# A change to a kernel

A Trainium2 kernel in Tile. Each change is traced through the code before it is run; then its result is given, and at the end why.

## The inputs

From the reference program:

~~~python
D_MODEL = 1024
BATCH = 1
SEQ = 1024
DEPTH = 1
EXPAND = 2
D_MIX = EXPAND * D_MODEL
RET_WIDTH = D_MIX // 2
MLA_WIDTH = D_MIX - RET_WIDTH
RET_V_DIM = 128
RET_QK_DIM = 64
RET_HEADS = RET_WIDTH // RET_V_DIM
MLA_V = 128
MLA_NOPE = 64
MLA_ROPE = 32
MLA_HEADS = MLA_WIDTH // MLA_V
Q_LORA = 384
KV_LORA = 256
CHUNK = 128
Q_BLOCK = 128
ROPE_BASE = 10000.0
EPS = 1e-6
SPLIT_SIZES = (
    RET_HEADS * RET_QK_DIM,
    RET_HEADS * RET_QK_DIM,
    RET_WIDTH,
    RET_WIDTH,
    Q_LORA,
    KV_LORA,
    MLA_ROPE,
    MLA_WIDTH,
)
D_IN = sum(SPLIT_SIZES)
kernel_name = "hybrid_retention_mla_block"
_drawn_inputs = setup_inputs
def setup_inputs(seed: int = 0) -> dict:
    key = jax.random.key(seed)
    ks = jax.random.split(key, 24)
    f32 = jnp.float32
    def nrm(k, shape, scale):
        return jax.random.normal(k, shape, f32) * scale
    def gain(k, shape):
        return 1.0 + 0.02 * jax.random.normal(k, shape, f32)
    x = jax.random.normal(ks[0], (BATCH, SEQ, D_MODEL), f32)
    c = jax.random.normal(ks[1], (BATCH, D_MODEL), f32)
    offsets = jax.random.randint(ks[2], (BATCH, 1), 0, 4096, dtype=jnp.int32)
    positions = jnp.arange(SEQ, dtype=jnp.int32)[None, :] + offsets
    heads = np.arange(RET_HEADS, dtype=np.float32)
    base_logit = jnp.asarray(np.log(2.0 ** (5.0 + heads) - 1.0), f32)
    return {
        "x": x,
        "c": c,
        "positions": positions,
        "norm_w": gain(ks[3], (D_MODEL,)),
        "w_ada": nrm(ks[4], (D_MODEL, 3 * D_MODEL), 0.2 * D_MODEL ** -0.5),
        "b_ada": nrm(ks[5], (3 * D_MODEL,), 0.02),
        "w_in": nrm(ks[6], (D_MODEL, D_IN), D_MODEL ** -0.5),
        "ret_decay_logit_fwd": base_logit + 0.1 * jax.random.normal(ks[7], (RET_HEADS,), f32),
        "ret_decay_logit_bwd": base_logit + 0.1 * jax.random.normal(ks[8], (RET_HEADS,), f32),
        "ret_gn_w": gain(ks[9], (RET_HEADS, RET_V_DIM)),
        "q_norm_w": gain(ks[10], (Q_LORA,)),
        "w_uq": nrm(ks[11], (Q_LORA, MLA_HEADS * (MLA_NOPE + MLA_ROPE)), Q_LORA ** -0.5),
        "kv_norm_w": gain(ks[12], (KV_LORA,)),
        "w_ukv": nrm(ks[13], (KV_LORA, MLA_HEADS * (MLA_NOPE + MLA_V)), KV_LORA ** -0.5),
        "qn_nope_w": gain(ks[14], (MLA_NOPE,)),
        "qn_rope_w": gain(ks[15], (MLA_ROPE,)),
        "kn_nope_w": gain(ks[16], (MLA_NOPE,)),
        "kn_rope_w": gain(ks[17], (MLA_ROPE,)),
        "mla_out_norm_w": gain(ks[18], (MLA_WIDTH,)),
        "w_out": nrm(ks[19], (D_MIX, D_MODEL), D_MIX ** -0.5),
    }
def setup_inputs(seed=0):
    import zlib
    import numpy as np
    out = dict(_drawn_inputs(seed))
    spreads = {}
    factors = {'norm_w': 8.0,
     'b_ada': 3.923,
     'ret_gn_w': 8.0,
     'q_norm_w': 8.0,
     'kv_norm_w': 8.0,
     'qn_nope_w': 8.0,
     'qn_rope_w': 8.0,
     'kn_nope_w': 8.0,
     'kn_rope_w': 8.0,
     'mla_out_norm_w': 8.0}
    for name, (base, spread) in spreads.items():
        noise = np.random.default_rng([zlib.crc32(name.encode()), seed]).standard_normal(out[name].shape)
        drawn = base * np.exp(spread * noise) if base else spread * noise
        out[name] = __import__('jax').numpy.asarray(drawn.astype(out[name].dtype))
    for name, factor in factors.items():
        out[name] = (out[name] * factor).astype(out[name].dtype)
    return out
~~~

## The kernel

This version passes the check below. Parts that the changes do not touch are left out, as marked.

~~~python
from contextlib import ExitStack
import numpy as np
import concourse.bass as bass
import concourse.tile as tile
from concourse import mybir
from concourse.masks import make_identity
F32 = mybir.dt.float32
F32R = mybir.dt.float32r
I32 = mybir.dt.int32
AF = mybir.ActivationFunctionType
ALU = mybir.AluOpType
AX = mybir.AxisListType
PSUM = bass.MemoryType.PSUM
DRAM = bass.MemoryType.DRAM
P = 128
D = 1024
S = 1024
KT = D // P
NT = S // P
H = 8
QL = 384
KL = 256
EPS = 1e-6
MAGIC = 12582912.0
def body(tc, I, O):
    nc = tc.nc
    V, A, G, T, SY = nc.vector, nc.scalar, nc.gpsimd, nc.tensor, nc.sync
    top = ExitStack()
    const = top.enter_context(tc.tile_pool(name="const", bufs=1))
    dram = top.enter_context(tc.tile_pool(name="dram", bufs=1, space=DRAM))
    def ctile(name, cols, dt=F32):
        return const.tile([P, cols], dt, name=name, tag=name)
    sm_in = ctile("small", SMALL_N)
    SY.dma_start(out=sm_in, in_=I["small"])
    pos_i = ctile("pos", NT, I32)
    A.dma_start(out=pos_i, in_=I["pos"])
    (c_sb, nw, bada, lgt, gnw, qnw, kvnw, qk96, rw, monw, rowc, invf, rel) = (
        sm_in[:, o:o + n] for o, n in SMALL.values())
    rel = rel.rearrange("p (a b) -> p a b", a=3)
    ident = ctile("ident", P)
    make_identity(nc, ident)
    ones = ctile("ones", 1)
    V.memset(ones, 1.0)
    neghalf = ctile("neghalf", 24)
    V.memset(neghalf, -0.5)
    epst = ctile("epst", 24)
    V.memset(epst, EPS)
    def rstd(out, ms, n):
        e = const.tile([P, 24], F32, name="rs_e", tag="rs_e", bufs=3)
        G.tensor_tensor(out=e[:, :n], in0=ms, in1=epst[:, :n], op=ALU.add)
        G.tensor_tensor(out=out, in0=e[:, :n], in1=neghalf[:, :n], op=ALU.pow)
    def mm3(out, lh, ll, rh, rl, first, last, **kw):
        T.matmul(out, lh, rh, start=first, stop=False, **kw)
        T.matmul(out, lh, rl, start=False, stop=False, **kw)
        T.matmul(out, ll, rh, start=False, stop=last, **kw)
    p_lat = None
    s_h = ExitStack()
    s_ring = ExitStack()
    p_h = s_h.enter_context(tc.tile_pool(name="ph", bufs=1, side="left", reuse_waits="tile"))
    p_ring = s_ring.enter_context(tc.tile_pool(name="ring", bufs=7, side="right", reuse_waits="tile"))
    def split(raw, shape, tag_h="wh", tag_l="wl", pool=None, eng=G):
        pool = pool or p_ring
        n = raw.shape[1]
        hi = pool.tile([P, n], F32R, name=tag_h, tag=tag_h)
        lo = pool.tile([P, n], F32R, name=tag_l, tag=tag_l)
        A.copy(out=hi, in_=raw)
        eng.tensor_tensor(out=lo, in0=raw, in1=hi, op=ALU.subtract)
        return hi.rearrange(*shape[0], **shape[1]), lo.rearrange(*shape[0], **shape[1])
    def wpage(src, n, k, pool=None, tag="wr", bufs=2):
        raw = (pool or p_ring).tile([P, n], F32, name="wr", tag=tag, bufs=bufs)
        SY.dma_start(out=raw, in_=src)
        return split(raw, (("p (k n) -> p k n",), {"k": k}))
    ps1 = ExitStack()
    pp = ps1.enter_context(tc.tile_pool(name="ps1", bufs=1, space=PSUM, reuse_waits="tile"))
    def acc(n=512):
        return pp.tile([P, n], F32, name="acc", tag="acc", bufs=NACC)
    def sm(n=512):
        return pp.tile([P, n], F32, name="sm", tag="sm", bufs=8 - NACC)
    hh = [p_h.tile([P, S], F32R, name=f"hh{k}", tag=f"hh{k}") for k in range(KT)]
    hl = [p_h.tile([P, S], F32R, name=f"hl{k}", tag=f"hl{k}") for k in range(KT)]
    modg = ctile("modg", KT)
    s_w = [None] * KT
    ts_ = lambda t: slice(t * P, (t + 1) * P)
    rts = ExitStack()
    p_rc = rts.enter_context(tc.tile_pool(name="rc", bufs=1, side="left", reuse_waits="tile"))
    st = ExitStack()
    p_st = st.enter_context(tc.tile_pool(name="start", bufs=1, side="left", reuse_waits="tile"))
    sc_col = ctile("sc_col", KT)
    A.activation(sc_col, c_sb, AF.Silu)
    sc = p_ring.tile([P, D], F32, name="sc", tag="wh")
    def bcast_row(dst, r):
        for half in range(2):
            ps = sm()
            for q in range(4):
                t = half * 4 + q
                T.matmul(ps[:, ts_(q)], r[:, t:t + 1].broadcast_to([P, P]), ident, start=True, stop=True)
            A.copy(out=dst[:, half * 512:(half + 1) * 512], in_=ps)
    bcast_row(sc, sc_col)
    xn = p_st.tile([P, KT, S], F32, name="xn", tag="xn")
    r_x = ctile("r_x", NT)
    msq = ctile("msq", NT)
    def wa_tile(f, pool, tag, bufs):
        wa = pool.tile([P, D], F32, name="wa", tag=tag, bufs=bufs)
        SY.dma_start(out=wa, in_=I["w_ada"][f])
        return wa
    ld = {}
    def load(*what):
        for kind, n in what:
            src = {"s": I["w_ada"][KT + n], "b": I["w_ada"][n], "x": I["x"][ts_(n)], "w": I["w_ret"][0][n % 4]}[kind]
            if kind == "w":
                t_ = p_ring.tile([P, D], F32, name="wr", tag="wr", bufs=2)
            elif kind == "x" and n in WLX:
                t_ = p_ring.tile([P, D], F32, name="xl", tag="wl")
            else:
                t_ = p_st.tile([P, D], F32, name="x", tag="xw", bufs=XW)
            SY.dma_start(out=t_, in_=src)
            ld[kind, n] = t_
    def x_tile(t, bank):
# ... lines 119 to 125 left out
        V.tensor_scalar(out=msq[:, t:t + 1], in0=msq[:, t:t + 1], scalar1=1.0 / D, scalar2=EPS, op0=ALU.mult, op1=ALU.add)
        G.tensor_tensor(out=r_x[:, t:t + 1], in0=msq[:, t:t + 1], in1=neghalf[:, 0:1], op=ALU.pow)
        V.tensor_scalar(out=x_, in0=x_, scalar1=r_x[:, t:t + 1], scalar2=None, op0=ALU.mult)
        for z in range(2):
            ps = bank()
            for q in range(4):
                T.transpose(ps[:, ts_(q)], x_[:, ts_(4 * z + q)], ident)
            dst, src = xn[:, 4 * z:4 * z + 4, ts_(t)], ps.rearrange("p (a b) -> p a b", a=4)
            if z == 0:
# ... lines 135 to 139 left out
    V.scalar_tensor_tensor(out=c1, in0=bada[:, KT:2 * KT], scalar=1.0, in1=nw, op0=ALU.add, op1=ALU.mult)
    def modulation(k):
        mp = p_st.tile([P, 2], F32, name="mp", tag="mp", bufs=3)
        for i, kind in enumerate("sb"):
            wa = ld[kind, k]
            V.scalar_tensor_tensor(out=wa, in0=wa, scalar=1.0, in1=sc, op0=ALU.mult, op1=ALU.mult,
                                   accum_out=mp[:, i:i + 1])
        b1 = p_st.tile([P, 2], F32, name="b1", tag="b1", bufs=3)
        V.scalar_tensor_tensor(out=b1[:, 0:1], in0=mp[:, 0:1], scalar=nw[:, k:k + 1], in1=c1[:, k:k + 1],
                               op0=ALU.mult, op1=ALU.add)
        V.tensor_tensor(out=b1[:, 1:2], in0=mp[:, 1:2], in1=bada[:, k:k + 1], op=ALU.add)
        b1s[k] = b1
    def features(k, half):
        sl = slice(half * 512, half * 512 + 512)
        A.activation(xn[:, k, sl], xn[:, k, sl], AF.Identity, bias=b1s[k][:, 1:2], scale=b1s[k][:, 0:1])
        i0 = A.copy(out=hh[k][:, sl], in_=xn[:, k, sl])
        V.tensor_tensor(out=hl[k][:, sl], in0=xn[:, k, sl], in1=hh[k][:, sl], op=ALU.subtract)
        return i0
    w0, acc0 = [], []
    def w_page(j):
        w0.append(split(ld["w", j], (("p (k n) -> p k n",), {"k": 2}), eng=V))
    def products(k, lo, hi):
        wh, wl = w0[k // 2]
        for t in range(lo, hi):
            mm3(acc0[t], hh[k][:, ts_(t)], hl[k][:, ts_(t)], wh[:, k % 2], wl[:, k % 2], k == 0, k == KT - 1)
    rtmp = p_ring.tile([P, 4, NT, 32], F32, name="rtmp", tag="wh")
    load(*(("x", t) for t in range(4)), ("s", 0), ("b", 0), ("w", 0), *(("x", t) for t in range(4, 8)))
# ... lines 167 to 174 left out
    for t in range(4, 8):
        x_tile(t, sm)
    acc0 += [sm() for _ in range(4)]
    for k in range(KT):
        if k:
            modulation(k)
        if k % 2 == 0 and k + 2 < KT:
            load(("w", k // 2 + 1))
        if 3 <= k + 2 < KT:
            load(("s", k + 2), ("b", k + 2))
        if k and k % 2 == 0:
            w_page(k // 2)
        for half in range(2):
# ... lines 188 to 194 left out
    V.scalar_tensor_tensor(out=lt[0], in0=lgt, scalar=-1.0, in1=lgt, op0=ALU.mult, op1=ALU.max)
    A.activation(lt[1], lt[0], AF.Exp, scale=-1.0)
    V.tensor_scalar(out=lt[2], in0=lt[1], scalar1=2.0, scalar2=None, op0=ALU.add)
    V.reciprocal(out=lt[2], in_=lt[2])
    V.tensor_tensor(out=lt[1], in0=lt[1], in1=lt[2], op=ALU.mult)
    V.tensor_tensor(out=lt[2], in0=lt[1], in1=lt[1], op=ALU.mult)
    V.memset(lt[3], 1.0 / 17.0)
    for m in (15, 13, 11, 9, 7, 5, 3, 1):
        V.tensor_tensor(out=lt[3], in0=lt[3], in1=lt[2], op=ALU.mult)
        V.tensor_scalar(out=lt[3], in0=lt[3], scalar1=1.0 / m, scalar2=None, op0=ALU.add)
    V.tensor_tensor(out=lt[3], in0=lt[3], in1=lt[1], op=ALU.mult)
    V.tensor_scalar(out=lt[4], in0=lgt, scalar1=0.0, scalar2=None, op0=ALU.min)
    V.scalar_tensor_tensor(out=lg, in0=lt[3], scalar=-2.0, in1=lt[4], op0=ALU.mult, op1=ALU.add)
    lgs = ctile("lgs", H)
    V.tensor_copy(out=lgs[0:64], in_=lg[0:64, 0:8])
    V.tensor_copy(out=lgs[64:128], in_=lg[64:128, 8:16])
    gch = ctile("gch", H)
    A.activation(gch, lgs, AF.Exp, scale=128.0)
    kfac = const.tile([P, H, 2], F32, name="kfac", tag="kfac")
    A.activation(kfac[:, :, 0], lg[:, 0:8], AF.Exp, scale=rowc[:, 0:1])
    A.activation(kfac[:, :, 1], lg[:, 8:16], AF.Exp, scale=rowc[:, 1:2])
    V.tensor_scalar(out=kfac, in0=kfac, scalar1=0.125, scalar2=None, op0=ALU.mult)
    qfac = p_rc.tile([P, H, P], F32, name="qfac", tag="qfac")
    mask = p_rc.tile([P, H, P], F32, name="mask", tag="mask")
    after = ExitStack()
    after.enter_context(tc.issue_after(x_last.ins))
    for h in range(H):
        A.activation(qfac[:, h], rel[:, 2], AF.Exp, scale=lgs[:, h:h + 1])
        mt = p_st.tile([P, P], F32, name="mt", tag="mt", bufs=2)
        m2 = p_st.tile([P, P], F32, name="m2", tag="m2", bufs=1)
        V.tensor_scalar(out=m2, in0=rel[:, 1], scalar1=lg[:, 8 + h:9 + h], scalar2=None, op0=ALU.mult)
        V.scalar_tensor_tensor(out=mt, in0=rel[:, 0], scalar=lg[:, h:h + 1], in1=m2, op0=ALU.mult, op1=ALU.add)
        A.activation(mask[:, h], mt, AF.Exp)
    after.close()
    V.tensor_scalar(out=mask, in0=mask, scalar1=0.125, scalar2=None, op0=ALU.mult)
    Cr = const.tile([P, NT, 32], F32, name="Cr", tag="Cr")
    Sr = const.tile([P, NT, 32], F32, name="Sr", tag="Sr")
    posf = ctile("posf", NT)
    V.tensor_copy(out=posf, in_=pos_i)
    ang, nn, nh, yy = (rtmp[:, j] for j in range(4))
    V.tensor_tensor(out=ang, in0=invf.unsqueeze(1).broadcast_to([P, NT, 32]),
                    in1=posf.unsqueeze(2).broadcast_to([P, NT, 32]), op=ALU.mult)
    def rnd(out, in_, scale, magic):
        V.tensor_scalar(out=out, in0=in_, scalar1=scale, scalar2=magic, op0=ALU.mult, op1=ALU.add)
        V.tensor_scalar(out=out, in0=out, scalar1=-magic, scalar2=None, op0=ALU.add)
    def axpy(n, cst):
        V.scalar_tensor_tensor(out=yy, in0=n, scalar=-cst, in1=yy, op0=ALU.mult, op1=ALU.add)
    rnd(nn, ang, float(np.float32(1 / (2 * np.pi))), MAGIC)
    rnd(nh, nn, 1.0, MAGIC * 4096.0)
    V.tensor_tensor(out=nn, in0=nn, in1=nh, op=ALU.subtract)
    rest, parts = TWO_PI, []
    for bits in (9, 21, 33):
        cst = np.floor(rest * 2.0 ** bits) / 2.0 ** bits
        parts.append(float(cst))
        rest -= cst
    parts.append(float(np.float32(rest)))
    V.tensor_copy(out=yy, in_=ang)
    for cst in parts:
# ... lines 253 to 258 left out
    V.tensor_scalar(out=yy, in0=yy, scalar1=PI_IN, scalar2=-PI_IN, op0=ALU.min, op1=ALU.max)
    after = tc.issue_after(x_last.ins)
    after.__enter__()
    A.activation(Sr, yy, AF.Sin)
    V.scalar_tensor_tensor(out=nn, in0=yy, scalar=-1.0, in1=yy, op0=ALU.mult, op1=ALU.max)
    V.tensor_scalar(out=nn, in0=nn, scalar1=-1.0, scalar2=HALF_PI, op0=ALU.mult, op1=ALU.add)
    A.activation(Cr, nn, AF.Sin)
    after.__exit__(None, None, None)
    st.close()
    p_ret = rts.enter_context(tc.tile_pool(name="ret", bufs=1, side="left", reuse_waits="tile"))
    retD = dram.tile([H, P, S], F32, name="retD")
    mgD = dram.tile([H, P, S], F32, name="mgD")
    rbuf = [p_ret.tile([P, 8, 64], F32, name=f"rb{i}", tag=f"rb{i}") for i in range(2)]
    qz = [[p_ret.tile([P, 2, P], F32R, name=f"qz{n}{i}", tag=f"qz{n}{i}") for n in "hl"] for i in range(2)]
    for z_ in qz:
        for b_ in z_:
            G.memset(b_.bitcast(F32), 0.0)
    for g in range(4):
        w = w0 if g == 0 else [wpage(I["w_ret"][g][j], 1024, 2) for j in range(4)]
        vv = []
        ST = p_ret.tile([P, NT, 2, P], F32, name="ST", tag="ST")
        sT = [None] * NT
        qdT = [None] * NT
        for t in range(NT):
            if g == 0 and t < NB0:
                ps = acc0[t]
            else:
                ps = acc()
                for k in range(KT):
                    wh, wl = w[k // 2]
                    mm3(ps, hh[k][:, ts_(t)], hl[k][:, ts_(t)], wh[:, k % 2], wl[:, k % 2], k == 0, k == KT - 1)
            v_ = p_ret.tile([P, 2, P], F32, name="v", tag="v", bufs=9)
            A.copy(out=v_.rearrange("p h d -> p (h d)"), in_=ps[:, 256:512])
            vv.append(v_)
            xq = ps[:, 0:256]
            if g == 0 and NACC <= t < NB0:
                xq = p_ret.tile([P, 256], F32, name="xq", tag="o", bufs=5)
                A.copy(out=xq, in_=ps[:, 0:256])
            xq = xq.rearrange("p (a d) -> p a d", d=32)
            t1 = p_ret.tile([P, 4, 2, 32], F32, name="t1", tag="t1", bufs=2)
            t2 = p_ret.tile([P, 4, 2, 32], F32, name="t2", tag="t2", bufs=2)
            V.tensor_tensor(out=t1.rearrange("p a b d -> p (a b) d"), in0=xq,
                            in1=Cr[:, t:t + 1].broadcast_to([P, 8, 32]), op=ALU.mult)
            V.tensor_tensor(out=t2.rearrange("p a b d -> p (a b) d"), in0=xq,
                            in1=Sr[:, t:t + 1].broadcast_to([P, 8, 32]), op=ALU.mult)
            r_ = rbuf[t % 2]
            rv = r_.rearrange("p (a z) d -> p a z d", z=2)[:, :, 0].rearrange("p a (b d) -> p a b d", b=2)
            G.tensor_tensor(out=rv[:, :, 0], in0=t1[:, :, 0], in1=t2[:, :, 1], op=ALU.subtract)
            G.tensor_tensor(out=rv[:, :, 1], in0=t1[:, :, 1], in1=t2[:, :, 0], op=ALU.add)
            V.tensor_copy(out=r_[:, 1:6:2], in_=r_[:, 0:5:2])
            kd = p_ret.tile([P, 2, 2, 64], F32, name="kd", tag="kd", bufs=2)
            V.tensor_tensor(out=kd, in0=r_[:, 4:7:2].unsqueeze(2).broadcast_to([P, 2, 2, 64]),
                            in1=kfac[:, 2 * g:2 * g + 2].unsqueeze(3).broadcast_to([P, 2, 2, 64]), op=ALU.mult)
            tp = sm(384)
            for h in range(2):
                T.transpose(tp[:, ts_(h)], r_[:, 2 * h:2 * h + 2].rearrange("p a b -> p (a b)"), ident)
            T.transpose(tp[:, ts_(2)], r_[:, 5:7].rearrange("p a b -> p (a b)"), ident)
            qdT_ = p_ret.tile([P, 2, P], F32, name="qdT", tag="qdT", bufs=8)
            V.tensor_tensor(out=qdT_, in0=tp[:, 0:256].rearrange("p (a b) -> p a b", a=2),
                            in1=qfac[:, 2 * g:2 * g + 2], op=ALU.mult)
            kTh, kTl = (p_ret.tile([P, P], F32R, name=f"kT{n}", tag=f"kT{n}", bufs=1) for n in "hl")
            A.copy(out=kTh, in_=tp[:, 256:384])
            V.tensor_tensor(out=kTl, in0=tp[:, 256:384], in1=kTh, op=ALU.subtract)
            qh_, ql_ = qz[t % 2]
            for h in range(2):
                hs = slice(64 * h, 64 * h + 64)
                A.copy(out=qh_[hs, h], in_=tp[hs, ts_(h)])
                V.tensor_tensor(out=ql_[hs, h], in0=tp[hs, ts_(h)], in1=qh_[hs, h], op=ALU.subtract)
            scp = sm(256)
            mm3(scp, kTh, kTl, qh_.rearrange("p a b -> p (a b)"), ql_.rearrange("p a b -> p (a b)"), True, True)
            sT_ = p_ret.tile([P, 2, P], F32, name="sT", tag="sT", bufs=8)
            V.tensor_tensor(out=sT_, in0=scp.rearrange("p (h d) -> p h d", h=2), in1=mask[:, 2 * g:2 * g + 2],
                            op=ALU.mult)
            sT[t], qdT[t] = sT_, qdT_
            kv = sm(256)
            for h in range(2):
                T.matmul(kv[:, ts_(h)], kd[:, h].rearrange("p a b -> p (a b)"), v_[:, h], start=True, stop=True)
            kvv = kv.rearrange("p (h d) -> p h d", h=2)
            if t < NT - 1:
                if t == 0:
                    V.tensor_copy(out=ST[0:64, 1], in_=kvv[0:64])
                else:
                    for h in range(2):
                        V.scalar_tensor_tensor(out=ST[0:64, t + 1, h], in0=ST[0:64, t, h],
                                               scalar=gch[0:64, 2 * g + h:2 * g + h + 1], in1=kvv[0:64, h],
                                               op0=ALU.mult, op1=ALU.add)
            if t > 0:
                A.copy(out=ST[64:128, t - 1], in_=kvv[64:128])
        for t in range(NT - 2, 0, -1):
            for h in range(2):
                V.scalar_tensor_tensor(out=ST[64:128, t - 1, h], in0=ST[64:128, t, h],
                                       scalar=gch[64:128, 2 * g + h:2 * g + h + 1], in1=ST[64:128, t - 1, h],
                                       op0=ALU.mult, op1=ALU.add)
        wg = [wpage(I["w_rg"][g][j], 1024, 4) for j in range(2)]
        sg = p_ret.tile([P, 2, S], F32, name="sg", tag="sg")
        for h in range(2):
            for half in range(2):
                ps = acc()
                for k in range(KT):
                    wh, wl = wg[k // 4]
                    rh = hh[k][:, half * 512:half * 512 + 512]
                    rl = hl[k][:, half * 512:half * 512 + 512]
                    mm3(ps, wh[:, k % 4, ts_(h)], wl[:, k % 4, ts_(h)], rh, rl, k == 0, k == KT - 1)
                A.activation(sg[:, h, half * 512:half * 512 + 512], ps, AF.Silu)
        for half in range(2):
            mv = p_ret.tile([P, 4, 2, 2], F32, name="mv", tag="mv", bufs=2)
            ob = []
            for q in range(4):
                t = half * 4 + q
                op = sm(256)
                lo, hi = (64, 128) if t == 0 else (0, 64) if t == NT - 1 else (0, 128)
                for h in range(2):
                    T.matmul(op[:, ts_(h)], sT[t][:, h], vv[t][:, h], start=True, stop=False)
                    T.matmul(op[:, ts_(h)], qdT[t][lo:hi, h], ST[lo:hi, t, h], start=False, stop=True)
                o_ = p_ret.tile([P, 2, P], F32, name="o", tag="o", bufs=5)
                A.copy(out=o_.rearrange("p h d -> p (h d)"), in_=op)
                for h in range(2):
                    bs = p_ret.tile([P, 6], F32, name="bs", tag="bs", bufs=4)
                    V.bn_stats(out=bs, in_=o_[:, h])
                    V.bn_aggr(out=mv[:, q, h], in_=bs)
                ob.append(o_)
            rst = p_ret.tile([P, 4, 2], F32, name="rst", tag="rst", bufs=2)
            rstd(rst.rearrange("p a b -> p (a b)"), mv[:, :, :, 1].rearrange("p a b -> p (a b)"), 8)
            for q in range(4):
                for h in range(2):
                    V.tensor_scalar(out=ob[q][:, h], in0=ob[q][:, h], scalar1=mv[:, q, h, 0:1],
                                    scalar2=rst[:, q, h:h + 1], op0=ALU.subtract, op1=ALU.mult)
            for h in range(2):
                tp = sm()
                for q in range(4):
                    T.transpose(tp[:, ts_(q)], ob[q][:, h], ident)
                ro = p_ret.tile([P, 512], F32, name="ro", tag="ro", bufs=2)
                V.scalar_tensor_tensor(out=ro, in0=tp, scalar=gnw[:, 2 * g + h:2 * g + h + 1],
                                       in1=sg[:, h, half * 512:half * 512 + 512], op0=ALU.mult, op1=ALU.mult)
                SY.dma_start(out=retD[2 * g + h, :, half * 512:half * 512 + 512], in_=ro)
    def mla_gate(n, pool, tag):
        wg = [wpage(I["w_mg"][n][j], 1024, 4) for j in range(2)]
        for h in range(2):
            for half in range(2):
                ps = acc()
                sl = slice(half * 512, half * 512 + 512)
                for k in range(KT):
                    wh, wl = wg[k // 4]
                    mm3(ps, wh[:, k % 4, ts_(h)], wl[:, k % 4, ts_(h)], hh[k][:, sl], hl[k][:, sl],
                        k == 0, k == KT - 1)
                mo = pool.tile([P, 512], F32, name=tag, tag=tag, bufs=2)
                A.activation(mo, ps, AF.Silu)
                A.dma_start(out=mgD[2 * n + h, :, sl], in_=mo)
    for n in range(MG0):
        mla_gate(n, p_ret, "ro")
    rts.close()
    s_ck, s_cq = ExitStack(), ExitStack()
    p_ck = s_ck.enter_context(tc.tile_pool(name="latk", bufs=1, side="right", reuse_waits="tile"))
    p_lat = s_cq.enter_context(tc.tile_pool(name="latq", bufs=1, side="right", reuse_waits="tile"))
    lw = ExitStack()
    p_lw = lw.enter_context(tc.tile_pool(name="latw", bufs=1, side="right", reuse_waits="tile"))
    cqh = [p_lat.tile([P, S], F32R, name=f"cqh{j}", tag=f"cqh{j}") for j in range(3)]
    cql = [p_lat.tile([P, S], F32R, name=f"cql{j}", tag=f"cql{j}") for j in range(3)]
    ckh = [p_ck.tile([P, S], F32R, name=f"ckh{j}", tag=f"ckh{j}") for j in range(2)]
    ckl = [p_ck.tile([P, S], F32R, name=f"ckl{j}", tag=f"ckl{j}") for j in range(2)]
    mtab = {}
    for i, (nm, tab) in enumerate((("Cq", Cr), ("Sq", Sr), ("Ck", Cr), ("Sk", Sr))):
        m = p_lat.tile([P, NT, 2, 16], F32, name=nm, tag=nm)
        w_ = rw[:, 32 * (i // 2):32 * (i // 2) + 32].rearrange("p (a d) -> p a d", a=2)
        V.tensor_tensor(out=m, in0=tab[:, :, 0:32:2].unsqueeze(2).broadcast_to([P, NT, 2, 16]),
                        in1=w_.unsqueeze(1).broadcast_to([P, NT, 2, 16]), op=ALU.mult)
        mtab[nm] = m
    krp = p_lat.tile([P, NT, 2, 16], F32, name="krp", tag="krp")
    def mla_rope(out, x, Ct, St, n, pool):
        t1 = pool.tile([P, n, 2, 16], F32, name=f"rp1_{n}", tag=f"rp1_{n}", bufs=2)
        t2 = pool.tile([P, n, 2, 16], F32, name=f"rp2_{n}", tag=f"rp2_{n}", bufs=2)
        V.tensor_tensor(out=t1, in0=x, in1=Ct.unsqueeze(1).broadcast_to([P, n, 2, 16]), op=ALU.mult)
        V.tensor_tensor(out=t2, in0=x, in1=St.unsqueeze(1).broadcast_to([P, n, 2, 16]), op=ALU.mult)
        G.tensor_tensor(out=out[:, :, 0], in0=t1[:, :, 0], in1=t2[:, :, 1], op=ALU.subtract)
        G.tensor_tensor(out=out[:, :, 1], in0=t1[:, :, 1], in1=t2[:, :, 0], op=ALU.add)
    def gate_column():
        sc2 = p_lw.tile([P, D], F32, name="sc2", tag="sc2")
        bcast_row(sc2, sc_col)
        for k in range(KT):
            wa = wa_tile(16 + k, p_lw, "wa", 1)
            V.scalar_tensor_tensor(out=wa, in0=wa, scalar=1.0, in1=sc2, op0=ALU.mult, op1=ALU.mult,
                                   accum_out=modg[:, k:k + 1])
        V.tensor_tensor(out=modg, in0=modg, in1=bada[:, 16:24], op=ALU.add)
    for unit in range(2):
# ... lines 443 to 446 left out
        for half in range(2):
            nrm = []
            if unit == 0 and half == 1:
                gate_column()
            for q in range(4):
                t = half * 4 + q
                ps = acc(n)
                for k in range(KT):
                    wh, wl = w[k // 2]
                    mm3(ps, hh[k][:, ts_(t)], hl[k][:, ts_(t)], wh[:, k % 2], wl[:, k % 2], k == 0, k == KT - 1)
                np_ = len(parts_)
                ss = p_lw.tile([P, 2], F32, name="ss", tag="ss", bufs=2)
                for i, (c0, c1) in enumerate(parts_):
                    jk = p_lw.tile([P, 384], F32, name="jk", tag="jk", bufs=1)
# ... lines 461 to 463 left out
                rr = p_lw.tile([P, 2], F32, name="rr", tag="rr", bufs=2)
                G.tensor_tensor(out=rr[:, :np_], in0=ss[:, :np_], in1=neghalf[:, :np_], op=ALU.pow)
                a_ = p_lw.tile([P, 384], F32, name="cn", tag="cn", bufs=6)
# ... lines 467 to 469 left out
                if unit == 1:
                    mla_rope(krp[:, t:t + 1], a_[:, 256:288].rearrange("p (n a d) -> p n a d", n=1, a=2),
                             mtab["Ck"][:, t], mtab["Sk"][:, t], 1, p_lw)
                nrm.append(a_)
            for j in range(len(his)):
                tp = sm()
                for q in range(4):
                    T.transpose(tp[:, ts_(q)], nrm[q][:, ts_(j)], ident)
                sl = slice(half * 512, half * 512 + 512)
                A.activation(his[j][:, sl], tp, AF.Copy, scale=wts[:, j:j + 1])
                V.scalar_tensor_tensor(out=los[j][:, sl], in0=tp, scalar=wts[:, j:j + 1], in1=his[j][:, sl],
                                       op0=ALU.mult, op1=ALU.subtract)
    for n in range(MG0, 4):
        mla_gate(n, p_lat, "mo")
    lw.close()
    xyD = dram.tile([KT, P, S], F32, name="xyD")
    so = ExitStack()
    p_o = so.enter_context(tc.tile_pool(name="reto", bufs=1, side="right", reuse_waits="tile"))
    ohl = [[p_o.tile([P, S], F32R, name=f"o{n}{k}", tag=f"o{n}{k}") for n in "hl"] for k in range(2)]
    raws = [p_o.tile([P, S], F32, name="wro", tag="wro", bufs=2) for _ in range(2)]
    s_h.close()
    p_o2 = so.enter_context(tc.tile_pool(name="reto2", bufs=1, side="left", reuse_waits="tile"))
    ohl += [[p_o2.tile([P, S], F32R, name=f"o{n}{k}", tag=f"o{n}{k}") for n in "hl"] for k in range(2, KT)]
    oh, ol = zip(*ohl)
    for k in range(KT):
        raw = raws[k] if k < 2 else p_o.tile([P, S], F32, name="wro", tag="wro", bufs=2)
        SY.dma_start(out=raw, in_=retD[k])
        A.copy(out=oh[k], in_=raw)
        eng = V if k % 2 == 0 else G
        eng.tensor_tensor(out=ol[k], in0=raw, in1=oh[k], op=ALU.subtract)
    for f in range(KT):
        wh, wl = wpage(I["w_out"][f][0], 1024, KT)
        for z in range(2):
            sl = slice(z * 512, z * 512 + 512)
            ps = acc() if z == 0 else sm()
            for k in range(KT):
                mm3(ps, wh[:, k], wl[:, k], oh[k][:, sl], ol[k][:, sl], k == 0, k == KT - 1)
            xt = p_o2.tile([P, 512], F32, name="xt", tag="xt", bufs=4)
            SY.dma_start(out=xt, in_=I["xT"][f][:, sl])
            V.scalar_tensor_tensor(out=xt, in0=ps, scalar=modg[:, f:f + 1], in1=xt, op0=ALU.mult, op1=ALU.add)
            A.dma_start(out=xyD[f][:, sl], in_=xt)
# ... lines 511 to 517 left out
    p_v = s_v.enter_context(tc.tile_pool(name="pv", bufs=1, side="left", reuse_waits="tile"))
    p_qk = s_qk.enter_context(tc.tile_pool(name="pqk", bufs=1, side="left", reuse_waits="tile"))
    p_uw = s_uw.enter_context(tc.tile_pool(name="uw", bufs=1, side="left", reuse_waits="tile"))
    vall = p_v.tile([P, H, S], F32, name="vall", tag="vall")
    sqa = p_v.tile([P, S], F32, name="sqa", tag="sqa")
    q4 = [p_qk.tile([P, 4, H, 96], F32, name=f"q4{i}", tag=f"q4{i}") for i in range(2)]
    k4 = [p_qk.tile([P, 4, H, 96], F32, name=f"k4{i}", tag=f"k4{i}") for i in range(2)]
    qs = [q4[t // 4][:, t % 4] for t in range(NT)]
    ks = [k4[t // 4][:, t % 4] for t in range(NT)]
    for t in range(NT):
        ss = p_uw.tile([P, 24], F32, name="ss2", tag="ss2", bufs=2)
        for z in range(2):
            ps = acc(384)
            for j in range(3):
                wh, wl = wuq[j]
                c_ = slice(384 * z, 384 * z + 384)
                mm3(ps, cqh[j][:, ts_(t)], cql[j][:, ts_(t)], wh[:, 0, c_], wl[:, 0, c_], j == 0, j == 2)
            hs = slice(4 * z, 4 * z + 4)
            pv_ = ps.rearrange("p (h d) -> p h d", h=4)
            A.copy(out=qs[t][:, hs], in_=pv_)
            sq = p_ring.tile([P, 4, 96], F32, name="sq2", tag="wr", bufs=2)
# ... lines 539 to 541 left out
        ps = acc()
        for j in range(2):
            wh, wl = wkv[j][0]
            mm3(ps, ckh[j][:, ts_(t)], ckl[j][:, ts_(t)], wh[:, 0, 0:512], wl[:, 0, 0:512], j == 0, j == 1)
        pk = ps.rearrange("p (h d) -> p h d", h=8)
        A.copy(out=ks[t][:, :, 0:64], in_=pk)
        sq = p_ring.tile([P, H, 64], F32, name="sq3", tag="wr", bufs=2)
        A.activation(sq, pk, AF.Square, scale=0.125)
        V.tensor_reduce(out=ss[:, 8:16], in_=sq, op=ALU.add, axis=AX.X)
        V.tensor_scalar(out=ss[:, 0:16], in0=ss[:, 0:16], scalar1=EPS, scalar2=None, op0=ALU.add)
        V.tensor_scalar(out=ss[:, 16:24], in0=ss[:, 16:24], scalar1=2.0, scalar2=EPS, op0=ALU.mult, op1=ALU.add)
        rr = p_uw.tile([P, 24], F32, name="rr2", tag="rr2", bufs=2)
# ... lines 554 to 564 left out
    p_hd = s_hd.enter_context(tc.tile_pool(name="hd", bufs=2, side="left", reuse_waits="tile"))
    sc_ = 96.0 ** -0.5
    def hd_pair(nm):
        return (p_hd.tile([P, S], F32R, name=nm + "h", tag=nm + "h"), p_hd.tile([P, S], F32R, name=nm + "l", tag=nm + "l"))
    def prep(h, bank):
        ops = {}
        def tr(nm, src, col, half):
            def go():
                if half == 0:
                    ops[nm] = hd_pair(nm)
                hi, lo = ops[nm]
                tp = bank()
                for q in range(4):
                    T.transpose(tp[0:96, ts_(q)], src[half * 4 + q][:, h], ident)
                sl = slice(half * 512, half * 512 + 512)
                A.activation(hi[0:96, sl], tp[0:96], AF.Copy, scale=qk96[0:96, col:col + 1])
                V.scalar_tensor_tensor(out=lo[0:96, sl], in0=tp[0:96], scalar=qk96[0:96, col:col + 1],
                                       in1=hi[0:96, sl], op0=ALU.mult, op1=ALU.subtract)
            return go
        def vsplit():
            vh = p_at.tile([P, S], F32R, name="vh", tag="vh", bufs=2)
            vl = p_at.tile([P, S], F32R, name="vl", tag="vl", bufs=2)
            A.copy(out=vh, in_=vall[:, h])
            G.tensor_tensor(out=vl, in0=vall[:, h], in1=vh, op=ALU.subtract)
            ops["v"] = (vh, vl)
        return ops, [tr("k", ks, 1, 0), tr("k", ks, 1, 1), tr("q", qs, 0, 0), tr("q", qs, 0, 1), vsplit]
    early = []
    def early_scores(i):
        (qh, ql), (kh, kl) = cur["q"], cur["k"]
        pr, st_ = early_pr[i], const.tile([P, 8], F32, name="ste", tag="ste", bufs=2)
        halves = []
        for half in range(2):
            sl = slice(half * 512, half * 512 + 512)
            ps = sm()
            mm3(ps, qh[0:96, ts_(i)], ql[0:96, ts_(i)], kh[0:96, sl], kl[0:96, sl], True, True)
            V.tensor_reduce(out=st_[:, half:half + 1], in_=ps, op=ALU.max, axis=AX.X)
            halves.append((ps, sl))
        V.tensor_scalar(out=st_[:, 2:3], in0=st_[:, 0:1], scalar1=st_[:, 1:2], scalar2=-sc_, op0=ALU.max, op1=ALU.mult)
        for half, (ps, sl) in enumerate(halves):
            A.activation(pr[:, sl], ps, AF.Exp, bias=st_[:, 2:3], scale=sc_, accum_out=st_[:, 3 + half:4 + half])
        V.tensor_tensor(out=st_[:, 5:6], in0=st_[:, 3:4], in1=st_[:, 4:5], op=ALU.add)
        V.reciprocal(out=st_[:, 6:7], in_=st_[:, 5:6])
        G.tensor_scalar(out=pr, in0=pr, scalar1=st_[:, 6:7], scalar2=0.0, op0=ALU.mult, op1=ALU.add)
        early.append(pr)
    early_pr = [p_hd.tile([P, S], F32, name="epr", tag="q" + nm) for nm in "hl"]
    cur, todo = prep(0, sm)
    for p_ in todo[:4]:
        p_()
    for z, c0, n, h0 in ((0, 512, 256, 0), (1, 0, 512, 2), (1, 512, 256, 6)):
        if h0 in EARLY:
            early_scores(EARLY.index(h0))
        for t in range(NT):
            ps = acc(n)
            for j in range(2):
                wh, wl = wkv[j][z]
                mm3(ps, ckh[j][:, ts_(t)], ckl[j][:, ts_(t)], wh[:, 0, c0:c0 + n], wl[:, 0, c0:c0 + n], j == 0, j == 1)
            A.copy(out=vall[:, h0:h0 + n // P, ts_(t)], in_=ps.rearrange("p (h d) -> p h d", d=P))
    s_ck.close()
# ... lines 623 to 625 left out
    p_at = at.enter_context(tc.tile_pool(name="att", bufs=1, side="right", reuse_waits="tile"))
    pps = at.enter_context(tc.tile_pool(name="ps2", bufs=2, space=PSUM, reuse_waits="tile"))
    todo[4]()
    def pt_bank():
        return pps.tile([P, 512], F32, name="pt", tag="pt", bufs=PT)
    def scores(ops, i):
        (qh, ql), (kh, kl) = ops["q"], ops["k"]
        sp = pps.tile([P, S], F32, name="sp", tag="sp")
        for half in range(2):
            sl = slice(half * 512, half * 512 + 512)
            mm3(sp[:, sl], qh[0:96, ts_(i)], ql[0:96, ts_(i)], kh[0:96, sl], kl[0:96, sl], True, True)
        st_ = p_at.tile([P, 4], F32, name="st", tag="st", bufs=4)
        V.tensor_reduce(out=st_[:, 0:1], in_=sp, op=ALU.max, axis=AX.X)
        V.tensor_scalar(out=st_[:, 1:2], in0=st_[:, 0:1], scalar1=-sc_, scalar2=None, op0=ALU.mult)
        pr = p_at.tile([P, S], F32, name="pr", tag="pr", bufs=2 + SKEW)
        A.activation(pr, sp, AF.Exp, bias=st_[:, 1:2], scale=sc_, accum_out=st_[:, 2:3])
        V.reciprocal(out=st_[:, 3:4], in_=st_[:, 2:3])
        G.tensor_scalar(out=pr, in0=pr, scalar1=st_[:, 3:4], scalar2=0.0, op0=ALU.mult, op1=ALU.add)
        return pr
    pbuf = {}
    def turn(pr, i):
        if i % 2 == 0:
            pbuf["h"] = [p_at.tile([P, 4, 256], F32R, name="ph", tag="ph", bufs=4) for _ in range(2)]
            pbuf["l"] = [p_at.tile([P, 4, 256], F32R, name="pl", tag="pl", bufs=4) for _ in range(2)]
        ph, pl = pbuf["h"], pbuf["l"]
        c_ = slice((i % 2) * P, (i % 2) * P + P)
        for half in range(2):
            tp = pt_bank()
            for q in range(4):
                T.transpose(tp[:, ts_(q)], pr[:, ts_(half * 4 + q)], ident)
            tv = tp.rearrange("p (a b) -> p a b", a=4)
            A.copy(out=ph[half][:, :, c_], in_=tv)
            V.tensor_tensor(out=pl[half][:, :, c_], in0=tv, in1=ph[half][:, :, c_], op=ALU.subtract)
    def values(ops, h, i):
        vh, vl = ops["v"]
        ph, pl = pbuf["h"], pbuf["l"]
        po = pps.tile([P, 256], F32, name="po", tag="po", bufs=PO)
        for j in range(NT):
            mm3(po, vh[:, ts_(j)], vl[:, ts_(j)], ph[j // 4][:, j % 4], pl[j // 4][:, j % 4], j == 0, j == NT - 1)
        sl = slice(256 * (i // 2), 256 * (i // 2) + 256)
        if h < H - 1:
            A.copy(out=vall[:, h, sl], in_=po)
            return
        sq = p_at.tile([P, 256], F32, name="sqh", tag="sqh", bufs=2)
        A.activation(sq, po, AF.Square)
        V.scalar_tensor_tensor(out=vall[:, h, sl], in0=po, scalar=monw[:, h:h + 1], in1=last["mg"][:, sl],
                               op0=ALU.mult, op1=ALU.mult)
        hi, lo = last["uh"]
        A.copy(out=hi[:, sl], in_=vall[:, h, sl])
        V.tensor_tensor(out=lo[:, sl], in0=vall[:, h, sl], in1=hi[:, sl], op=ALU.subtract)
        V.tensor_tensor(out=sqa[:, sl], in0=sqa[:, sl], in1=sq, op=ALU.add)
    def head_end(h):
        if h == 0:
            A.activation(sqa, vall[:, h], AF.Square)
        elif h < H - 1:
            sq = p_at.tile([P, S], F32, name="sqh", tag="sqh", bufs=2)
            G.tensor_tensor(out=sq, in0=vall[:, h], in1=vall[:, h], op=ALU.mult)
            G.tensor_tensor(out=sqa, in0=sqa, in1=sq, op=ALU.add)
        if h < H - 1:
            mg = p_at.tile([P, S], F32, name="mg", tag="mg", bufs=2)
            SY.dma_start(out=mg, in_=mgD[h])
            V.tensor_scalar(out=mg, in0=mg, scalar1=monw[:, h:h + 1], scalar2=None, op0=ALU.mult)
            G.tensor_tensor(out=vall[:, h], in0=vall[:, h], in1=mg, op=ALU.mult)
    uh, w3, last = {}, {}, {}
    def usplit(h, hi, lo, eng):
        def go():
            A.copy(out=hi, in_=vall[:, h])
            eng.tensor_tensor(out=lo, in0=vall[:, h], in1=hi, op=ALU.subtract)
            uh[h] = (hi, lo)
        return go
    def w3page(f):
        def go():
            raw = p_at.tile([P, D], F32, name="mg", tag="mg", bufs=2)
            SY.dma_start(out=raw, in_=I["w_out"][f][1])
            hi, lo = w3h[:, f % 3], w3l[:, f % 3]
            A.copy(out=hi, in_=raw)
            G.tensor_tensor(out=lo, in0=raw, in1=hi, op=ALU.subtract)
            w3[f] = (hi, lo)
        return go
    def last_begin():
        last["mg"] = p_at.tile([P, S], F32, name="mg", tag="mg", bufs=2)
        SY.dma_start(out=last["mg"], in_=mgD[H - 1])
    heads, queue = {0: cur}, []
    for n in range(H * NT + SKEW):
        h, i = divmod(n, NT)
        if n < H * NT:
            if i == 0 and h + 1 < H:
                heads[h + 1], todo = prep(h + 1, pt_bank)
            elif i == 0:
                u3h = p_qk.tile([P, 3, S], F32R, name="u3h", tag="q40")
                u3l = p_qk.tile([P, 3, S], F32R, name="u3l", tag="q41")
                w3h = p_qk.tile([P, 3, D], F32R, name="w3h", tag="k40")
                w3l = p_qk.tile([P, 3, D], F32R, name="w3l", tag="k41")
                todo = [w3page(0), usplit(0, *hd_pair("k"), G), usplit(1, *hd_pair("q"), V), w3page(1),
                        usplit(2, u3h[:, 0], u3l[:, 0], V), usplit(3, u3h[:, 1], u3l[:, 1], G)]
                last_begin()
                uh[H - 1] = last["uh"] = (u3h[:, 2], u3l[:, 2])
            pr = early[n] if n < len(EARLY) else scores(heads[h], i)
        if n >= SKEW:
            lh, li, lp = queue.pop(0)
            turn(lp, li)
            if li % 2:
# ... lines 728 to 730 left out
        if n < H * NT:
            for at_, go in zip(PREP_0 if h == 0 else PREP_AT if h + 1 < H else range(1, NT), todo):
                if at_ == i:
                    go()
            queue.append((h, i, pr))
    usplit(4, p_at.tile([P, S], F32R, name="vh", tag="vh", bufs=2), p_at.tile([P, S], F32R, name="vl", tag="vl", bufs=2), G)()
    usplit(5, *hd_pair("k"), G)()
    usplit(6, *hd_pair("q"), V)()
    rb3 = sqa
    def branch_norm():
        ssq = pps.tile([P, 256], F32, name="po", tag="po", bufs=PO)
# ... lines 742 to 744 left out
        V.tensor_scalar(out=ms3, in0=ssq[:, 0:NT], scalar1=1.0 / 1024, scalar2=EPS, op0=ALU.mult, op1=ALU.add)
        r3 = ctile("r3", NT)
        G.tensor_tensor(out=r3, in0=ms3, in1=neghalf[:, :NT], op=ALU.pow)
        for z in range(2):
            ps = pt_bank()
            for q in range(4):
                t = 4 * z + q
                T.matmul(ps[:, ts_(q)], r3[:, t:t + 1].broadcast_to([P, P]), ident, start=True, stop=True)
            A.copy(out=rb3[:, z * 512:z * 512 + 512], in_=ps)
    for f in range(KT):
# ... lines 755 to 757 left out
        if f == KT - 1:
            out = [pt_bank()[:, 0:256] for _ in range(3)] + [pps.tile([P, 256], F32, name="po", tag="po", bufs=PO)]
        elif f % 3 == 2:
            out = [pt_bank(), pt_bank()]
        else:
            ys = pps.tile([P, S], F32, name="sp", tag="sp")
# ... lines 764 to 766 left out
        for y, sl in zip(out, cols):
            for k in range(H):
                uh_, ul_ = uh[k]
                mm3(y, hi[:, ts_(k)], lo[:, ts_(k)], uh_[:, sl], ul_[:, sl], k == 0, k == H - 1)
        if f == 0:
            branch_norm()
        for y, sl in zip(out, cols):
            xt = p_at.tile([P, n], F32, name="pl", tag="pl", bufs=4)
            SY.dma_start(out=xt, in_=xyD[f][:, sl])
            yt = p_at.tile([P, n], F32, name="pr", tag="pr", bufs=2 + SKEW)
            V.tensor_tensor(out=yt, in0=y, in1=rb3[:, sl], op=ALU.mult)
            V.scalar_tensor_tensor(out=xt, in0=yt, scalar=modg[:, f:f + 1], in1=xt, op0=ALU.mult, op1=ALU.add)
            SY.dma_start(out=O["out"][ts_(f), sl], in_=xt)
    at.close()
    s_hd.close()
    s_qk.close()
    s_v.close()
    top.close()
SMALL, SMALL_N = {}, 0
for _n, _w in (("c", KT), ("norm_w", KT), ("b_ada", 24), ("logits", 16), ("gn_w", H), ("q_norm_w", 3), ("kv_norm_w", 2),
               ("qk96", 2), ("rope_w", 64), ("mla_out_norm_w", H), ("rowc", 8), ("invf", 32), ("rel", 3 * P)):
    SMALL[_n] = (SMALL_N, _w)
    SMALL_N += _w
PT, PO, SKEW = 3, 1, 2
PREP_AT = (0, 1, 3, 5, 6)
PREP_0 = (2, 4, 5, 6, 6)
NB0, NACC, XW = 8, 4, 8
WLX = (6, 7)
XDVE, KACT = (3, 6), 1
MG0 = 2
EARLY = (2, 6)
TWO_PI = 2 * np.pi
PI_IN = 3.1415925
HALF_PI = float(np.float32(np.pi / 2))
def layout(x, c, positions, norm_w, w_ada, b_ada, w_in, ret_decay_logit_fwd, ret_decay_logit_bwd, ret_gn_w,
           q_norm_w, w_uq, kv_norm_w, w_ukv, qn_nope_w, qn_rope_w, kn_nope_w, kn_rope_w, mla_out_norm_w, w_out):
    col = lambda a: np.ascontiguousarray(a.reshape(-1, P).T)
    i = np.arange(P, dtype=np.float32)
    a = {}
    a["x"] = x[0]
    a["xT"] = x[0].T.reshape(KT, P, S)
    a["c"] = col(c[0])
    a["pos"] = col(positions[0])
    a["norm_w"] = col(norm_w)
    a["b_ada"] = col(b_ada)
    a["w_ada"] = w_ada.T.reshape(24, P, D)
    a["logits"] = np.broadcast_to(np.concatenate([ret_decay_logit_fwd, ret_decay_logit_bwd]), (P, 16))
    a["gn_w"] = ret_gn_w.T
# ... lines 815 to 831 left out
    a["rel"] = rel.reshape(P, 3 * P)
    a["small"] = np.concatenate([a.pop(n) for n in SMALL], 1)
    q, k, v, g = (w_in[:, s:e] for s, e in ((0, 512), (512, 1024), (1024, 2048), (2048, 3072)))
    cq, ckv, mg = w_in[:, 3072:3456], w_in[:, 3456:3744], w_in[:, 3744:]
# ... lines 836 to 847 left out
    a["w_out"] = w_out.reshape(2, KT, P, KT, P).transpose(3, 0, 2, 1, 4).reshape(KT, 2, P, D)
    return {n: np.ascontiguousarray(m) for n, m in a.items()}
def kernel(**inputs):
    import concourse.bacc as bacc
    from concourse.bass_utils import run_bass_kernel_spmd
    arrays = layout(**{n: np.asarray(a) for n, a in inputs.items()})
    nc = bacc.Bacc("TRN2", target_bir_lowering=False, num_devices=1)
    ins = {n: nc.dram_tensor(n, a.shape, mybir.dt.from_np(a.dtype), kind="ExternalInput").ap()
           for n, a in arrays.items()}
    outs = {"out": nc.dram_tensor("out", (D, S), F32, kind="ExternalOutput").ap()}
    with tile.TileContext(nc, schedule_with_timeline_sim=True) as tc:
        body(tc, ins, outs)
    r = run_bass_kernel_spmd(nc, [arrays], core_ids=[0])
    return np.ascontiguousarray(r.results[0]["out"].T)[None]
~~~

## The check

Each version is built for the chip and then run in the instruction-level simulator with its race detector on. The run must end, and the outputs must be finite and agree with the reference within bounds. A version can fail by a data race, a semaphore race, a deadlock, NaN or inf, wrong values, a read of memory that it has not written, or a refusal by the build. The simulator fills memory that was never written with NaN and refuses most reads of bytes that still belong to an earlier tile. Tile gives a tile its slot at its first write; tiles of one tag take their slots in the order in which the code first writes them, while other ready work may be reordered; a deadlock over slots is found when the kernel is built. The race detector takes semaphore waits and drains, with what follows from them, as order. Queue order serves between TensorE's matmuls and transposes, except in the row-tile case below; on another engine it does not order a compute instruction's write after an earlier compute instruction's read, whatever the distance. It also counts as data races, when nothing orders them, two engines on one PSUM bank and 32-partition quadrant, reads included; two matmuls from different row tiles of one tiling mode into one bank and quadrant; and two Pool instructions in which different Q7 cores both read or both write the same 16 partitions, the cores being counted from each operand's start partition. A wait on an engine's compute instruction covers its earlier compute instructions. Most reads of SBUF or PSUM bytes last written under another tensor's name are refused, padding included.

## Change 1, to the kernel above

~~~diff
--- before.py
+++ after.py
@@ -52,7 +52,7 @@
     def mm3(out, lh, ll, rh, rl, first, last, **kw):
         T.matmul(out, lh, rh, start=first, stop=False, **kw)
         T.matmul(out, lh, rl, start=False, stop=False, **kw)
-        T.matmul(out, ll, rh, start=False, stop=last, **kw)
+        return T.matmul(out, ll, rh, start=False, stop=last, **kw)
     p_lat = None
     s_h = ExitStack()
     s_ring = ExitStack()
@@ -273,6 +273,10 @@
     for z_ in qz:
         for b_ in z_:
             G.memset(b_.bitcast(F32), 0.0)
+    pending = []
+    def turn_outputs(last):
+        with tc.issue_after(last.ins):
+            pending.pop(0)()
     for g in range(4):
         w = w0 if g == 0 else [wpage(I["w_ret"][g][j], 1024, 2) for j in range(4)]
         vv = []
@@ -286,7 +290,9 @@
                 ps = acc()
                 for k in range(KT):
                     wh, wl = w[k // 2]
-                    mm3(ps, hh[k][:, ts_(t)], hl[k][:, ts_(t)], wh[:, k % 2], wl[:, k % 2], k == 0, k == KT - 1)
+                    last = mm3(ps, hh[k][:, ts_(t)], hl[k][:, ts_(t)], wh[:, k % 2], wl[:, k % 2], k == 0, k == KT - 1)
+                if pending and t == PEND:
+                    turn_outputs(last)
             v_ = p_ret.tile([P, 2, P], F32, name="v", tag="v", bufs=9)
             A.copy(out=v_.rearrange("p h d -> p (h d)"), in_=ps[:, 256:512])
             vv.append(v_)
@@ -351,16 +357,17 @@
                                        op0=ALU.mult, op1=ALU.add)
         wg = [wpage(I["w_rg"][g][j], 1024, 4) for j in range(2)]
         sg = p_ret.tile([P, 2, S], F32, name="sg", tag="sg")
-        for h in range(2):
+        def gate(h):
             for half in range(2):
                 ps = acc()
                 for k in range(KT):
                     wh, wl = wg[k // 4]
                     rh = hh[k][:, half * 512:half * 512 + 512]
                     rl = hl[k][:, half * 512:half * 512 + 512]
-                    mm3(ps, wh[:, k % 4, ts_(h)], wl[:, k % 4, ts_(h)], rh, rl, k == 0, k == KT - 1)
+                    last = mm3(ps, wh[:, k % 4, ts_(h)], wl[:, k % 4, ts_(h)], rh, rl, k == 0, k == KT - 1)
                 A.activation(sg[:, h, half * 512:half * 512 + 512], ps, AF.Silu)
-        for half in range(2):
+            return last
+        def outputs(half):
             mv = p_ret.tile([P, 4, 2, 2], F32, name="mv", tag="mv", bufs=2)
             ob = []
             for q in range(4):
@@ -383,14 +390,21 @@
                 for h in range(2):
                     V.tensor_scalar(out=ob[q][:, h], in0=ob[q][:, h], scalar1=mv[:, q, h, 0:1],
                                     scalar2=rst[:, q, h:h + 1], op0=ALU.subtract, op1=ALU.mult)
-            for h in range(2):
-                tp = sm()
-                for q in range(4):
-                    T.transpose(tp[:, ts_(q)], ob[q][:, h], ident)
-                ro = p_ret.tile([P, 512], F32, name="ro", tag="ro", bufs=2)
-                V.scalar_tensor_tensor(out=ro, in0=tp, scalar=gnw[:, 2 * g + h:2 * g + h + 1],
-                                       in1=sg[:, h, half * 512:half * 512 + 512], op0=ALU.mult, op1=ALU.mult)
-                SY.dma_start(out=retD[2 * g + h, :, half * 512:half * 512 + 512], in_=ro)
+            def finish(g=g, sg=sg):
+                for h in range(2):
+                    tp = sm()
+                    for q in range(4):
+                        T.transpose(tp[:, ts_(q)], ob[q][:, h], ident)
+                    ro = p_ret.tile([P, 512], F32, name="ro", tag="ro", bufs=2)
+                    V.scalar_tensor_tensor(out=ro, in0=tp, scalar=gnw[:, 2 * g + h:2 * g + h + 1],
+                                           in1=sg[:, h, half * 512:half * 512 + 512], op0=ALU.mult, op1=ALU.mult)
+                    SY.dma_start(out=retD[2 * g + h, :, half * 512:half * 512 + 512], in_=ro)
+            pending.append(finish)
+        gate(0)
+        outputs(0)
+        last = gate(1)
+        turn_outputs(last)
+        outputs(1)
     def mla_gate(n, pool, tag):
         wg = [wpage(I["w_mg"][n][j], 1024, 4) for j in range(2)]
         for h in range(2):
@@ -399,8 +413,10 @@
                 sl = slice(half * 512, half * 512 + 512)
                 for k in range(KT):
                     wh, wl = wg[k // 4]
-                    mm3(ps, wh[:, k % 4, ts_(h)], wl[:, k % 4, ts_(h)], hh[k][:, sl], hl[k][:, sl],
-                        k == 0, k == KT - 1)
+                    last = mm3(ps, wh[:, k % 4, ts_(h)], wl[:, k % 4, ts_(h)], hh[k][:, sl], hl[k][:, sl],
+                               k == 0, k == KT - 1)
+                if pending and h:
+                    turn_outputs(last)
                 mo = pool.tile([P, 512], F32, name=tag, tag=tag, bufs=2)
                 A.activation(mo, ps, AF.Silu)
                 A.dma_start(out=mgD[2 * n + h, :, sl], in_=mo)
@@ -794,6 +810,7 @@
 WLX = (6, 7)
 XDVE, KACT = (3, 6), 1
 MG0 = 2
+PEND = 1
 EARLY = (2, 6)
 TWO_PI = 2 * np.pi
 PI_IN = 3.1415925
~~~

### Trace

**Step 1. The hunks in order.**
- `mm3` now returns its third matmul. No memory is touched.
- `pending` and `turn_outputs(last)` are added: pop one closure and trace it inside `tc.issue_after(last.ins)`.
- In the group loop the accumulating branch keeps `last`; at `t == PEND` a pending closure is traced. This touches the order of PSUM tags `acc` and `sm`.
- The gate loop becomes `gate(h)`, returning its last matmul. It touches `acc`, `sg`, and the ring pages in `wg`.
- The output loop becomes `outputs(half)`. Its tail becomes `finish`, appended to `pending`. It touches tags `o`, `ro`, `sm`, and `retD`.
- The new sequence is `gate(0)`, `outputs(0)`, `last = gate(1)`, `turn_outputs(last)`, `outputs(1)`.
- `mla_gate` keeps `last` and drains `pending` when `h` is 1.
- `PEND = 1` is added.

**Step 2. Names and closures.** Does each delayed closure see the right objects?
- `def finish(g=g, sg=sg)` binds the group and the gate tile at definition. `ob` and `half` are locals of that call of `outputs`, so a later call does not replace them.
- `gate` and `outputs` read `wg`, `sg`, `sT`, `qdT`, `vv` and `ST` from `body`, but both are called in the same trip that defines them.
- `last` in `gate` and `mla_gate` is local. In `body` it is a matmul until `uh, w3, last = {}, {}, {}` rebinds it, before `last_begin` or `values` uses it as a dictionary.
- `turn_outputs` has its own parameter.

For group 1, half 1, traced in group 2, `finish` still writes `retD[2]` and `retD[3]`, columns 512 to 1023, with `gnw` columns 2 and 3. The indices hold.

**Step 3. Counting the queue of closures.** Can `pop(0)` take the wrong one, or is one left behind?
- Group 0: every `t` is below `NB0 = 8`, so the else branch never runs, and `pending` is empty anyway. After `gate(1)` the list is [half 0] and is popped; `outputs(1)` leaves [half 1].
- Group 1, `t = 0`: `t == PEND` is false. At `t = 1` the list is popped to empty. Group 1's half 0 is appended and popped, then half 1 is left. Group 2 is alike.
- Group 3 leaves [half 1]. `mla_gate(0, p_ret, "ro")` skips it at `h = 0` and pops it at `h = 1, half = 0`. At `half = 1`, and in all later calls, the list is empty.

`MG0 = 2`, so the drain comes before `rts.close()`. All sixteen half-row blocks of `retD` are written before the loop that reads `retD[k]`.

**Step 4. Is every value read by a delayed `finish` already written?** `gate(0)` writes `sg[:, 0]`, both halves. `outputs(0)` computes and normalises `ob`, and does not read `sg`. `gate(1)` writes `sg[:, 1]`. Only then does `finish` for half 0 read `sg[:, h, 0:512]` for both heads. `finish` for half 1 comes later still. The split from one loop to two calls leaves no unwritten part of `sg`.

**Step 5. Lifetime of `sg`, which has one slot.** Group 1's `sg` tile is created after its `t` loop and first written by the Silu in its `gate(0)`. Group 0's delayed `finish` is traced at `t = 1` of group 1, so the last reader of the old tile precedes the first writer of the new one. The release has no dependency on later code. For group 3 the reader is in `mla_gate`, and no fifth `sg` exists.

**Step 6. Lifetime of `o`, five slots.** `outputs(0)` writes four tiles, which stay alive through `gate(1)`. `gate(1)` takes no `o`. `finish` for half 0 reads them for the last time before `outputs(1)` first writes four more, so the peak need is four plus one being reused. Half 1's four survive into the next group's `t = 0` and `t = 1`. Would the `xq` tiles of the same tag collide there? They need `g == 0 and NACC <= t < NB0`, and in group 0 they are read before `outputs(0)`. The five slots suffice.

**Step 7. PSUM slots and the new edges.** Each of `acc` and `sm` has four banks. In group 1 the `acc` order is gate(1)'s two, `t = 0`, `t = 1`. In `sm` it is the previous four `op`, then `t = 0`'s `tp`, `scp`, `kv`, then `finish`'s two `tp`, then `t = 1`'s three.

Can `finish` wait on something traced after it? Its transposes need `ob`, already normalised from earlier `mv` and `rst`, and must follow `last`, the third product of `k = 7` for `t = 1`. That matmul needs an `acc` bank, freed by earlier Silu or earlier `t` readers, and the pages `w`. The `t = 1` bank itself is read later by `v_` and the rope multiplies, but `finish` does not need it freed. All edges run forward in the traced order.

At the gate site, `last` belongs to `gate(1)` `half = 1`; at the `mla_gate` site to `h = 1, half = 0`. Both precede the block. No cycle closes.

**Step 8. Ring pages.** `wh` and `wl` have seven slots. Group 1 needs four `w` pages while group 0's two `wg` pages may live: six. Then its own two `wg` join the four: six again. `finish` reads no page, so delaying it holds none. `wr`, two slots, is freed by `split` alone. A `retD` store behind page loads on SY delays only the two `ro` slots, and those loads need no `ro`.

**Step 9. `ro`, two slots, shared with `mo` in `mla_gate`.** The order for `n = 0` is `mo`, `mo`, then `finish`'s `ro`, `ro`, then two more `mo`. Each is stored by a DMA immediately after being filled, so none is live across a later allocation that needs it. Both have shape `[P, 512]`, so the tag does not grow.

**Step 10. Other buffers and accumulation.** `ST`, `sT`, `qdT` and `v` are read for the last time in the undelayed part of `outputs`, so their counts of 1, 8, 8 and 9 meet the same lifetimes. In `op`, head 0's pair finishes before head 1's `start=True`; the Trainium skill's PSUM page says that a first matmul clears the written bits over a whole bank for its quadrants but not the data, so closed sums survive. `finish`'s transposes go to separately allocated banks, never into an open `acc` group.

The partial-row products `lo:hi` at `t = 0` and `t = 7` use different `op` tiles. A bank reused by a `finish` transpose is first drained by `A.copy(..., in_=op)`, which waits for its products.

**Step 11. Operands and return object.** The transposes, the Vector operation (one PSUM input, `tp`, with `sg` in SBUF) and the SY store are the former instructions moved. `last.ins` needs a matmul call to return an instruction handle; the printed code uses `.ins` on `x_last`, whose assignment is left out. Nothing printed contradicts it.

**Step 12. Weighing.** No fault was found in values, lifetimes or ordering. The riskiest new access is the delayed read of `sg` and `ob` in the following group. It is closed by `def finish(g=g, sg=sg)` together with `if pending and t == PEND`, which traces the reader before the next `gate(0)` writes the sole `sg` slot. The residual doubt is how the builder takes the edges of `issue_after` on TensorE. The forecast is that the version passes.

Verdict before the run: it passes the check (chance of passing: 88 in 100).

### Result

The version passed the check. It also gave the right result on a Trainium2 chip.

## Why change 1 passed

A near version produced NaN or inf:

~~~text
NonfiniteError: retD_748 has 65536 nan elements, 50%
~~~

From that version to this one:

~~~diff
--- before.py
+++ after.py
@@ -391,5 +391,5 @@
                     V.tensor_scalar(out=ob[q][:, h], in0=ob[q][:, h], scalar1=mv[:, q, h, 0:1],
                                     scalar2=rst[:, q, h:h + 1], op0=ALU.subtract, op1=ALU.mult)
-            def finish():
+            def finish(g=g, sg=sg):
                 for h in range(2):
                     tp = sm()
~~~

The change delays the second `finish` of groups 0 to 2 until `t == PEND` of the next group, when the loop variable `g` has already moved on. The code's own rule decides: a Python closure reads an enclosing variable when it is called, while a default argument is fixed at definition. `def finish(g=g, sg=sg)` therefore keeps the store `retD[2 * g + h, :, half * 512:half * 512 + 512]` on the rows of the group that made `ob`.

The near version has `def finish():`. Group 0's second half then runs with g = 1, group 1's with 2, group 2's with 3, and group 3's with 3 in `mla_gate`. So `retD[0]` and `retD[1]`, columns 512 to 1023, are written by nobody.

One row block is 128 × 1024 = 131072 elements, and its unwritten half is 65536, the message's 50%. The read is likely `SY.dma_start(out=raw, in_=retD[k])` at k = 0, though the message names only the tensor. The misdirected stores would also use the wrong `gnw` column.

Capturing `sg` was not what mattered at these sites: at `t == PEND` the next group's `sg` is not yet created, so the free name still means the old tile. `ob` and `half` are locals of each `outputs` call and are safe in both versions.

The trace in hindsight. Step 2 decided it: it checked that `g` is fixed at definition and worked out rows 2 and 3 for group 1, and Step 3's pop count makes all 16 blocks written. Step 12 names the `sg` and `ob` reads as riskiest; the near run points to the row index `g`.

Step 10 is false at one site: "A bank reused by a finish transpose is first drained by `A.copy(..., in_=op)`". By Step 7's own order, `tp`, `scp` and `kv` of t = 0 come in between. With four banks taken in turn, the second `tp` of `finish` reuses the bank of `tp` of t = 0, drained by its Scalar and Vector readers.

Step 11 leaned on the unseen assignment of `x_last`; the pass settles that `.ins` works and that the `issue_after` edges close no cycle.

To carry over. When a block inside a loop becomes a closure called in a later trip, check each free name's value at the call, and recount which output blocks are then written.
